# A change to a kernel

A Trainium2 kernel in raw Bass. Each change is traced through the code before it is run; then its result is given, and at the end why.

## The inputs

From the reference program:

~~~python
D_MODEL = 1024
BATCH = 1
SEQ = 512
DEPTH = 1
A_HEADS = 8
A_HEAD_DIM = 128
A_WIDTH = A_HEADS * A_HEAD_DIM
IDX_HEADS = 8
IDX_DIM = 64
TOPK_MAX = 256
Q_BLOCK = 64
B_HEADS = 8
B_KEY_DIM = 128
B_VAL_DIM = 128
B_QK_WIDTH = B_HEADS * B_KEY_DIM
B_V_WIDTH = B_HEADS * B_VAL_DIM
CONV_WIDTH = 4
CHUNK = 64
ROPE_THETA = 500000.0
ROPE_FRACTION = 4
EPS = 1e-6
SPLIT_SIZES = (A_WIDTH, A_WIDTH, A_WIDTH, A_WIDTH,
               IDX_HEADS * IDX_DIM, IDX_DIM, IDX_HEADS,
               B_QK_WIDTH, B_QK_WIDTH, B_V_WIDTH, B_V_WIDTH, B_HEADS, B_HEADS,
               D_MODEL, D_MODEL)
D_IN = 4 * A_WIDTH + IDX_HEADS * IDX_DIM + IDX_DIM + IDX_HEADS + 2 * B_QK_WIDTH + 2 * B_V_WIDTH + 2 * B_HEADS + 2 * D_MODEL
kernel_name = "hybrid_dsa_gdn_gated_merge_block"
_drawn_inputs = setup_inputs
def setup_inputs(seed: int = 0) -> dict:
    key = jax.random.key(seed)
    ks = jax.random.split(key, 20)
    nrm = jax.random.normal
    d = D_MODEL
    conv_ch = 2 * B_QK_WIDTH + B_V_WIDTH
    dt = jnp.exp(jax.random.uniform(ks[10], (DEPTH, B_HEADS), minval=np.log(1e-3), maxval=np.log(1e-1)))
    return {
        "x": nrm(ks[0], (BATCH, SEQ, d), jnp.float32),
        "c": nrm(ks[1], (BATCH, d), jnp.float32),
        "positions": (jnp.arange(SEQ, dtype=jnp.int32)[None, :]
                      + jax.random.randint(ks[2], (BATCH, 1), 0, 1024, dtype=jnp.int32)),
        "w_ada": nrm(ks[3], (DEPTH, d, 3 * d), jnp.float32) * (0.5 * d ** -0.5),
        "b_ada": nrm(ks[4], (DEPTH, 3 * d), jnp.float32) * 0.01,
        "pre_norm_gain": 1.0 + 0.05 * nrm(ks[5], (DEPTH, d), jnp.float32),
        "post_norm_gain": 1.0 + 0.05 * nrm(ks[6], (DEPTH, d), jnp.float32),
        "w_in": nrm(ks[7], (DEPTH, d, D_IN), jnp.float32) * d ** -0.5,
        "idx_k_ln_gain": 1.0 + 0.05 * nrm(ks[8], (DEPTH, IDX_DIM), jnp.float32),
        "idx_k_ln_bias": 0.02 * nrm(ks[9], (DEPTH, IDX_DIM), jnp.float32),
        "dn_conv_w": nrm(ks[11], (DEPTH, CONV_WIDTH, conv_ch), jnp.float32) * CONV_WIDTH ** -0.5,
        "dn_a_log": jnp.log(jax.random.uniform(ks[12], (DEPTH, B_HEADS), minval=1.0, maxval=16.0)),
        "dn_dt_bias": dt + jnp.log(-jnp.expm1(-dt)),
        "dn_norm_gain": 1.0 + 0.05 * nrm(ks[13], (DEPTH, B_VAL_DIM), jnp.float32),
        "w_a_out": nrm(ks[14], (DEPTH, A_WIDTH, d), jnp.float32) * A_WIDTH ** -0.5,
        "w_b_out": nrm(ks[15], (DEPTH, B_V_WIDTH, d), jnp.float32) * B_V_WIDTH ** -0.5,
        "w_o": nrm(ks[16], (DEPTH, d, d), jnp.float32) * d ** -0.5,
    }
def setup_inputs(seed=0):
    import zlib
    import numpy as np
    out = dict(_drawn_inputs(seed))
    spreads = {}
    factors = {'b_ada': 3.62, 'idx_k_ln_gain': 4.176, 'idx_k_ln_bias': 6.978, 'dn_norm_gain': 2.752}
    for name, (base, spread) in spreads.items():
        noise = np.random.default_rng([zlib.crc32(name.encode()), seed]).standard_normal(out[name].shape)
        drawn = base * np.exp(spread * noise) if base else spread * noise
        out[name] = __import__('jax').numpy.asarray(drawn.astype(out[name].dtype))
    for name, factor in factors.items():
        out[name] = (out[name] * factor).astype(out[name].dtype)
    return out
~~~

## The kernel

This version passes the check below. Parts that the changes do not touch are left out, as marked.

~~~python
from contextlib import ExitStack
import numpy as np
import concourse.bass as bass
from concourse import mybir
ALU = mybir.AluOpType
ACT = mybir.ActivationFunctionType
AX_X = mybir.AxisListType.X
F32 = mybir.dt.float32
F32R = mybir.dt.float32r
BF16 = mybir.dt.bfloat16
I32 = mybir.dt.int32
P = 128
D = 1024
S = 512
KT = D // P
NT = S // P
HEADS = 8
HD = 128
IDX_HEADS, IDX_DIM = 8, 64
TOPK = min(256, S // 4)
CONV = 4
THETA = 500000.0
EPS = 1e-6
AW = HEADS * HD
COL_AQ, COL_AK, COL_AV, COL_AZ = 0, AW, 2 * AW, 3 * AW
COL_IQ = 4 * AW
COL_IK = COL_IQ + IDX_HEADS * IDX_DIM
COL_BQ = COL_IK + IDX_DIM + IDX_HEADS
COL_BK, COL_BV, COL_BZ = COL_BQ + AW, COL_BQ + 2 * AW, COL_BQ + 3 * AW
COL_BETA = COL_BQ + 4 * AW
COL_GA = COL_BETA + 2 * HEADS
COL_GB = COL_GA + D
D_IN = COL_GB + D
N_SMALL = IDX_DIM + IDX_HEADS + 2 * HEADS
SM_IW, SM_BETA, SM_DECAY = IDX_DIM, IDX_DIM + IDX_HEADS, IDX_DIM + IDX_HEADS + HEADS
FILL = -1.0e38
TAKEN = -3.0e38
MASKED = -1.0e30
LEVELS = [1, 2, 4, 8, 16, 32, 64]
(C_ID, C_TRIU, C_LOW, C_TRIL, C_FILL, C_MASKED, C_ONES, C_NEG1LOW, C_NEG) = range(9)
N_CST = C_NEG + len(LEVELS)
R_CONV, R_GAIN, R_BADA, R_C = 0, CONV * 24, CONV * 24 + 8, CONV * 24 + 24
R2_LNG, R2_LNB, R2_NG = 0, 1, 2
U_SMALL, U_IQ, U_GATE, U_LOOP = 0, 1, 5, 13
Q_LOOP = 5
ITERS = 3 * 8
Q_OUT = Q_LOOP + 4 * ITERS
U_OUT = U_LOOP + 4 * ITERS
RING = 4
OUT_COLS = [0, 128, 384, 256, 512, 640, 896, 768]
ROUNDS = 16
# ... lines 52 to 74 left out
    def __init__(self, sem, steps, ahead=0):
        self.sem, self.steps, self.made, self.ahead = sem, list(steps), 0, ahead
        assert len(set(self.steps)) == len(self.steps)
    def at(self, step, h=0):
        return self.sem, (h + self.ahead) * len(self.steps) + (self.steps.index(step) + 1)
    def count_ahead(self, eng):
        eng.sem_inc(self.sem, self.ahead * len(self.steps))
    def inc(self, step):
        assert self.steps[self.made % len(self.steps)] == step, (step, self.steps[self.made % len(self.steps)])
        self.made += 1
        return self.sem, 1
def before_first(h):
    return isinstance(h, int) and h < 0
def build(nc, x, c, positions, w_ada, b_ada, pre_gain, post_gain, w_in, ln_gain, ln_bias, conv_w, a_log, dt_bias,
          norm_gain, w_a_out, w_b_out, w_o, cst_in, cols_in, out):
    with ExitStack() as ctx:
        program(nc, ctx, x, c, positions, w_ada, b_ada, pre_gain, post_gain, w_in, ln_gain, ln_bias, conv_w, a_log,
                dt_bias, norm_gain, w_a_out, w_b_out, w_o, cst_in, cols_in, out)
def program(nc, ctx, x, c, positions, w_ada, b_ada, pre_gain, post_gain, w_in, ln_gain, ln_bias, conv_w, a_log,
            dt_bias, norm_gain, w_a_out, w_b_out, w_o, cst_in, cols_in, out):
    cursor = [-(-nc.sbuf_base // 64) * 64]
    def place(name, shape, dt=F32, at=None):
        size = int(np.prod(shape[1:])) * (2 if dt == BF16 else 4)
        size = -(-size // 64) * 64
        if at is None:
            at = cursor[0]
            cursor[0] += size
        t = nc.alloc_sbuf_tensor_at(name, list(shape), dt, offset=at)
        ends[name] = at + size
        return t
# ... lines 105 to 115 left out
    gsc = place("gsc", [P, 10, NT, HEADS])
# ... lines 117 to 131 left out
    U = place("U", [P, 2, NT, P])
    vb = place("vb", [P, 2, NT, P])
    kd = place("kd", [P, 2, NT, P])
    intra = place("intra", [P, 2, NT, P])
    qe = place("qe", [P, 2, S])
    kbe = place("kbe", [P, 2, NT, P])
    zb_at = cursor[0]
    zb = place("zb", [P, 2, S])
    work0 = cursor[0]
    rows = place("rows", [P, 3, 3 + S + 1])
    y3 = place("y3", [P, 3, S])
    yy_at = cursor[0]
    yy = place("yy", [P, 2, NT, P])
    kn = place("kn", [P, NT, P])
    kT = place("kT", [P, S])
    E = place("E", [P, S])
    L = place("L", [P, NT, P])
    T = place("T", [P, NT, P])
    after_solve = cursor[0]
    zraw_at = cursor[0]
    zraw = place("zraw", [P, S])
    tz = place("tz", [P, S])
    wTn_at = cursor[0]
    wTn = place("wTn", [P, S])
    o_tok = place("o_tok", [P, NT, P])
    state = place("state", [P, P])
    vnew = place("vnew", [P, P])
# ... lines 159 to 165 left out
    sst = place("sst", [P, 2, 8])
# ... lines 167 to 169 left out
    cursor[0] = work0
# ... lines 171 to 176 left out
    cursor[0] = par0 + HEADS * S * 4
# ... lines 178 to 199 left out
    cursor[0] = par0
# ... lines 201 to 207 left out
    cursor[0] = yy_at
# ... lines 209 to 216 left out
    ps = ctx.enter_context(nc.psum_tensor("ps", [P, 8, S], F32))
    def bank(b):
        return ps[:, b, :]
    def tiles(ap):
        return ap.rearrange("p (i f) -> p i f", i=NT)
    ident, triu, ones = cst[:, C_ID, :], cst[:, C_TRIU, :], cst[:, C_ONES, :]
    def over_tiles(block):
        return cst[:, block:block + 1, :].to_broadcast([P, NT, P])
    G, GC, GL, BETA, EGC, EKD, EGL, BEGC, HBETA, TMP = range(10)
    def gh(slot, h, n=P):
        v = gsc[:, slot, :, bass.ds(h, 1)] if not isinstance(h, int) else gsc[:, slot, :, h:h + 1]
        return v.to_broadcast([P, NT, n]) if n > 1 else v
    def gcol(slot, h, i):
        return gsc[:, slot, i, bass.ds(h, 1)] if not isinstance(h, int) else gsc[:, slot, i, h:h + 1]
    def per_tile(ap, n=P):
        return ap.unsqueeze(2).to_broadcast([P, NT, n])
    def gflat(slot, h):
        return gh(slot, h, 1)
    def pcol_at(n, h):
        return pcol[:, 0, n + h:n + h + 1] if isinstance(h, int) else pcol[:, 0, bass.ds(h + n, 1)]
    def head_slot(buf, h):
        return buf[:, h, :]
    def blk(i):
        return slice(i * P, (i + 1) * P)
    def sem(name):
        return ctx.enter_context(nc.semaphore(name))
    def steps(name, names, ahead=0):
        return Steps(sem(name), names, ahead)
# ... lines 245 to 252 left out
    LV = LEVELS[1:]
# ... lines 254 to 266 left out
    idx_dve = steps("idx_dve", ["sm", "mu", "mus", "cent", "csq", "var", "iw", "z", "az", "kd0", "kd1", "beta", "sp1", "sp", "g"]
                    + [f"{a}{n}" for n in range(4) for a in ("sh", "ss")]
                    + ["kx", "ksh", "kss", "kcc", "kE", "kO", "gc", "dkd", "begc", "hbeta"] + [f"ad{n}" for n in range(4)]
                    + [f"s{hd}_{qt}" for hd in range(8) for qt in (1, 2, 3)]
                    + [f"{a}{qt}" for qt in (1, 2, 3) for a in ("tril", "fill")] + ["m0", "gb", "gp"])
# ... lines 272 to 276 left out
    solve_pe = steps("solve_pe", ["k", "q", "P", "v", "kn", "gram", "qk", "LT"]
                 + [f"{a}{s}" for s in LV for a in (("Z", "dU", "dT") if s < 64 else ("Z", "dU"))])
    solve_act = steps("solve_act", [f"k{i}" for i in range(NT)] + ["E"] + [f"q{i}" for i in range(NT)] + ["dec", "kT"])
    solve_dve = steps("solve_dve", ["kn", "y1", "yup", "ylo", "kbe", "kd", "vb", "L", "A", "T0", "T1", "U0", "U1"]
                  + [f"{a}{s}" for s in LV for a in (("Z", "U", "T") if s < 64 else ("Z", "U"))])
    solve_pool = steps("solve_pool", ["gbt", "msk", "rnk", "sbe", "skd", "mlow", "beta", "mup", "msq", "rnq", "qe"])
    scan_pe = steps("scan_pe", ["wT", "V0", "O0", "S0", "V1", "O1", "S1", "V2", "O2", "S2", "V3", "O3", "oT"], 1)
    scan_act = steps("scan_act", ["wTn", "o0", "o1", "o2", "o3", "so0", "so1", "so2", "so3"], 1)
    scan_dve = steps("scan_dve", ["vn0", "st0", "vn1", "st1", "vn2", "st2", "vn3", "on", "og"], 1)
    scan_pool = steps("scan_pool", ["r2", "ms", "ms2", "rs", "f"], 1)
    a_mask = steps("a_mask", ["m1", "m2", "m3"])
    a_act = steps("a_act", ["q", "k", "v", "z", "tanh"])
# ... lines 289 to 301 left out
    def passed(eng):
        eng.sem_inc(waits_passed, 1)
    def q_of(it, j):
        return Q_LOOP + 4 * it + j
    def raw_value(slot, round_):
        return (round_ + 1) * 16 + (16 if slot == 0 else 0)
# ... lines 308 to 327 left out
        def columns(w, col):
            return w.rearrange("(k p) n -> p k n", p=P)[:, :, bass.ds(col, P)]
# ... lines 330 to 346 left out
        def load(it, j, src):
            slot = (1 + j) % RING
            if isinstance(it, int) and it == 0:
                sp.wait_ge(*idx_pe.at(f"gate{4 + j}"))
            else:
                sp.wait_ge(lo_made, q_of(it, j) - RING + 1)
                passed(sp)
            sp.dma_start(raw[:, slot, :, :], src).then_inc(s_raw[slot], 16)
# ... lines 355 to 374 left out
    def _(pe):
        scan_pe.count_ahead(pe)
        def group(out_ap, terms):
            for n, (a, b) in enumerate(terms):
                mm = pe.matmul(out_ap, a, b, start=(n == 0), stop=(n == len(terms) - 1))
            return mm
        def project(q, slot, rhs_hi, rhs_lo, ks, m=P, bank_no=None, first_uses=0):
            out_ap = ps[0:m, bank_no, :]
            for k in ks:
                if k == 0:
                    pe.wait_ge(hi_made, q + 1)
                    pe.wait_ge(lo_made, q + 1)
                pe.matmul(out_ap, w_hi[:, slot, k, 0:m], rhs_hi(k), start=(k == 0), stop=False)
                pe.matmul(out_ap, w_hi[:, slot, k, 0:m], rhs_lo(k), start=False, stop=False)
                mm = pe.matmul(out_ap, w_lo[:, slot, k, 0:m], rhs_hi(k), start=False, stop=(k == KT - 1))
                if k == KT - 1:
                    mm.then_inc(unit_done, 1)
        def h_rhs(k):
            return h_hi[:, k, :]
        def hl_rhs(k):
            return h_lo[:, k, :]
        def ob_lo_rhs(k):
            return ob_lo[k // half][:, k % half, :]
        def part(it, rnd, rhs=(h_rhs, hl_rhs)):
            j, ks = rnd // 4, range(2 * (rnd % 4), 2 * (rnd % 4) + 2)
            b = (1 + j) % 2
            if rnd % 4 == 0:
                pe.wait_ge(bank_free[b], 2 * it + (Q_LOOP + j) // 2)
            project(q_of(it, j), (1 + j) % RING, rhs[0], rhs[1], ks, bank_no=b)
        EARLY = 4
# ... lines 405 to 408 left out
        def condition(ks):
            for k in ks:
                pe.wait_ge(s_ada[k], 16)
                for n in range(4):
                    mm = pe.matmul(bank(2 + n), cb[:, k, :], w_ada_sb[:, k, n * S:(n + 1) * S], start=(k == 0),
                                   stop=(k == KT - 1))
            return mm
# ... lines 416 to 418 left out
        XB = [0, 1, 6, 7]
# ... lines 420 to 428 left out
        def whole(q, m=P):
            if q >= 2:
                pe.wait_ge(bank_free[q % 2], q // 2)
            project(q, q % RING, h_rhs, hl_rhs, range(KT), m, q % 2)
# ... lines 433 to 469 left out
        def prepare(h, rnd):
            if rnd == 15:
                if before_first(h - 1):
                    pe.wait_ge(*idx_act.at("r7_3"))
                else:
                    pe.wait_ge(*solve_dve.at("T32", h - 1))
                for name, b, y in (("k", 5, 1), ("q", 4, 0)):
                    pe.wait_ge(*conv_dve.at(name + "s", h))
                    for i in range(NT):
                        mm = pe.transpose(ps[:, b, blk(i)], y3[:, y, blk(i)], ident)
                    mm.then_inc(*solve_pe.inc(name))
        def solve(h, par, rnd):
            if rnd == 0:
                pe.wait_ge(*solve_pool.at("gbt", h))
                for i in range(NT):
                    mm = pe.matmul(ps[:, 2, blk(i)], L[:, i, :], triu, start=True, stop=True)
                mm.then_inc(*solve_pe.inc("P"))
            elif rnd == 1:
                pe.wait_ge(*conv_dve.at("vs", h))
                if not before_first(h - 1):
                    pe.wait_ge(*solve_dve.at("U64", h - 1))
                for i in range(NT):
                    mm = pe.transpose(ps[:, 3, blk(i)], y3[:, 2, blk(i)], ident)
                mm.then_inc(*solve_pe.inc("v"))
                pe.wait_ge(*solve_dve.at("y1", h))
                pe.wait_ge(*solve_act.at("E", h))
                for i in range(NT):
                    mm = pe.transpose(ps[:, 2, blk(i)], kn[:, i, :], ident)
                mm.then_inc(*solve_pe.inc("kn"))
            elif rnd == 2:
                pe.wait_ge(*solve_act.at("kT", h))
                pe.wait_ge(*solve_dve.at("kd", h))
                for i in range(NT):
                    mm = pe.matmul(ps[:, 5, blk(i)], kT[:, blk(i)], kT[:, blk(i)], start=True, stop=True)
                mm.then_inc(*solve_pe.inc("gram"))
                for i in range(NT):
                    mm = pe.matmul(ps[:, 4, blk(i)], kT[:, blk(i)], y3[:, 0, blk(i)], start=True, stop=True)
                mm.then_inc(*solve_pe.inc("qk"))
            elif rnd == 3:
                pe.wait_ge(*solve_dve.at("L", h))
                pe.wait_ge(*solve_dve.at("vb", h))
                for i in range(NT):
                    mm = pe.transpose(ps[:, 3, blk(i)], L[:, i, :], ident)
                mm.then_inc(*solve_pe.inc("LT"))
            elif rnd % 2 == 0:
                s = LEVELS[rnd // 2 - 1]
                if s == 2:
                    pe.wait_ge(*solve_dve.at("A", h))
                    pe.wait_ge(*solve_dve.at("U1", h))
                else:
                    pe.wait_ge(*solve_dve.at(f"U{s // 2}", h))
                for i in range(NT):
                    mm = pe.matmul(ps[:, 2, blk(i)], L[:, i, :], U[:, par, i, :], start=True, stop=True)
                mm.then_inc(*solve_pe.inc(f"Z{s}"))
            if rnd % 2 == 1 and rnd >= 5:
                s = LEVELS[rnd // 2 - 1]
                pe.wait_ge(*solve_dve.at(f"Z{s}", h))
                pe.wait_ge(*solve_dve.at("T1" if s == 2 else f"T{s // 2}", h))
                for i in range(NT):
                    mm = pe.matmul(ps[:, 3, blk(i)], T[:, i, :], kn[:, i, :], start=True, stop=True)
                mm.then_inc(*solve_pe.inc(f"dU{s}"))
                if s < 64:
                    for i in range(NT):
                        mm = pe.matmul(ps[:, 4, blk(i)], kn[:, i, :], T[:, i, :], start=True, stop=True)
                    mm.then_inc(*solve_pe.inc(f"dT{s}"))
        def scan(h, par, rnd):
            if rnd == 0:
                pe.wait_ge(*solve_dve.at("U64", h))
                pe.wait_ge(*solve_dve.at("kbe", h))
                if before_first(h - 1):
                    pe.wait_ge(*idx_act.at("gate7"))
                else:
                    if not before_first(h - 1):
                        pe.wait_ge(*scan_dve.at("og", h - 1))
                for i in range(NT):
                    mm = pe.matmul(ps[:, 7, blk(i)], kbe[:, par, i, :], U[:, par, i, :], start=True, stop=True)
                mm.then_inc(*scan_pe.inc("wT"))
            elif 1 <= rnd <= 8 and rnd % 2 == 1:
                i = rnd // 2
                if i == 0:
                    if not before_first(h - 1):
                        pe.wait_ge(*scan_act.at("o3", h - 1))
                else:
                    pe.wait_ge(*scan_act.at(f"o{i - 1}", h))
                    pe.wait_ge(*scan_dve.at(f"st{i - 1}", h))
                mm = pe.matmul(ps[:, 6, 0:P], U[:, par, i, :], vb[:, par, i, :], start=True, stop=(i == 0))
                if i > 0:
                    if i == 1:
                        pe.wait_ge(*scan_act.at("wTn", h))
                    mm = pe.matmul(ps[:, 6, 0:P], wTn[:, blk(i)], state[:], start=False, stop=True)
                mm.then_inc(*scan_pe.inc(f"V{i}"))
            elif 1 <= rnd <= 8:
                i = rnd // 2 - 1
                pe.wait_ge(*scan_dve.at(f"vn{i}", h))
                if i == 0:
                    pe.wait_ge(*solve_pool.at("qe", h))
                    pe.wait_ge(*scan_act.at("wTn", h))
                if i > 0:
                    pe.matmul(ps[:, 6, P:2 * P], qe[:, par, blk(i)], state[:], start=True, stop=False)
                pe.matmul(ps[:, 6, P:2 * P], intra[:, par, i, :], vnew[:], start=(i == 0), stop=True).then_inc(
                    *scan_pe.inc(f"O{i}"))
                if i < NT - 1:
                    pe.matmul(ps[:, 7, 0:P], kd[:, par, i, :], vnew[:], start=True, stop=True).then_inc(
                        *scan_pe.inc(f"S{i}"))
            elif rnd == 12:
                pe.wait_ge(*scan_dve.at("on", h))
                for i in range(NT):
                    mm = pe.transpose(ps[:, 7, blk(i)], o_tok[:, i, :], ident)
                mm.then_inc(*scan_pe.inc("oT"))
        def attend(h, rnd):
            if rnd == 0:
# ... lines 581 to 610 left out
        for rnd in range(ROUNDS):
            prepare(0, rnd)
            part(0, rnd)
        for rnd in range(ROUNDS):
# ... lines 615 to 625 left out
        for rnd in range(ROUNDS):
# ... lines 627 to 629 left out
        for rnd in range(ROUNDS):
# ... lines 631 to 637 left out
        def mixed_part(it, rnd):
            j = rnd // 4
            if j >= 2 and rnd % 2 == 0 and isinstance(it, int):
                name, n = ("ob", "oa")[j - 2], rnd % 4 // 2
                pe.wait_ge(*parts_dve.at(f"{name}_lo{n}"))
            part(it, rnd, ((h_rhs, hl_rhs), (h_rhs, hl_rhs), (lambda k: ob_hi[:, k, :], ob_lo_rhs),
                           (lambda k: oa_hi[:, k, :], lambda k: oa_lo[:, k, :]))[j])
        for rnd in range(ROUNDS):
# ... lines 646 to 678 left out
    def _(act):
        scan_act.count_ahead(act)
        def split(q, slot, raw_at, n=P):
            act.wait_ge(s_raw[slot], raw_at)
            if isinstance(q, int) and q < RING:
                if q == 0:
                    act.wait_ge(*pro_act.at("cos"))
                    act.wait_ge(*pro_act.at("sinI"))
            else:
                act.wait_ge(unit_done, q - RING + 1)
            act.activation(w_hi[:, slot, :, 0:n], raw[:, slot, :, 0:n], ACT.Copy).then_inc(hi_made, 1)
        def split_ahead(it, rnd):
            if rnd % 4 == 1:
                j = rnd // 4 + 2
                slot = (1 + j) % RING
                split(q_of(it, j), slot, (it + (3 + (1 + j) // RING) + 1) * 16 + (16 if slot == 0 else 0))
        def arrived(it, j):
            act.wait_ge(unit_done, q_of(it, j) + 1)
        def proj_bank(j):
            return (1 + j) % 2
# ... lines 699 to 718 left out
        def take(q, out_ap, step, m=P):
            act.wait_ge(unit_done, q + 1)
            act.activation(out_ap, ps[0:m, q % 2, :], ACT.Copy).then_inc(*idx_act.inc(step))
        def freed(q, step):
            act.wait_ge(*idx_act.at(step))
            act.sem_inc(bank_free[q % 2], 1)
# ... lines 725 to 787 left out
            def tanh(name, j):
                act.wait_ge(*conv_dve.at(name + "3", h))
                if not before_first(h if name != "q" else h - 1):
                    act.wait_ge(*conv_dve.at("zs" if name == "q" else {"k": "qs", "v": "ks"}[name], h if name != "q" else h - 1))
                act.activation(tz[:], y3[:, j, :], ACT.Tanh, scale=0.5).then_inc(*conv_act.inc(f"tanh_{name}"))
# ... lines 793 to 810 left out
        def delta_z(h, rnd):
            if rnd == 1:
                unit(h, 3, "z")
                act.wait_ge(*conv_dve.at("vs", h))
                act.activation(tz[:], zraw[:], ACT.Tanh, scale=0.5).then_inc(*conv_act.inc("tanh_z"))
        def solve(h, par, rnd):
            if rnd == 0:
                act.wait_ge(*solve_pe.at("P", h))
                if not before_first(h - 1):
                    act.wait_ge(*solve_pool.at("qe", h - 1))
                act.activation(E[:], bank(2), ACT.Exp).then_inc(*solve_act.inc("E"))
                for i in range(NT):
                    act.activation(junk[:, (4 + i) * P:(5 + i) * P], ps[:, 4, blk(i)], ACT.Square,
                                   accum_out=st8[:, par, 4 + i:5 + i]).then_inc(*solve_act.inc(f"q{i}"))
                act.wait_ge(*solve_dve.at("ylo", h))
                act.activation(yy[:], yy[:], ACT.Exp).then_inc(*solve_act.inc("dec"))
            elif rnd == 1:
                act.wait_ge(*solve_pe.at("kn", h))
                act.activation(kT[:], bank(2), ACT.Copy).then_inc(*solve_act.inc("kT"))
        def scan(h, par, rnd):
            if rnd == 0:
                act.wait_ge(*scan_pe.at("wT", h))
                if not before_first(h - 1):
                    act.wait_ge(*scan_pe.at("V3", h - 1))
                act.activation(wTn[:], bank(7), ACT.Copy, scale=-1.0).then_inc(*scan_act.inc("wTn"))
            elif 1 <= rnd <= 8 and rnd % 2 == 0:
                i = rnd // 2 - 1
                act.wait_ge(*scan_pe.at(f"O{i}", h))
                if i == 0:
                    if not before_first(h - 1):
                        act.wait_ge(*scan_pe.at("oT", h - 1))
                act.activation(o_tok[:, i, :], ps[:, 6, P:2 * P], ACT.Copy).then_inc(*scan_act.inc(f"o{i}"))
            elif rnd == 9:
                act.wait_ge(*scan_act.at("o3", h))
                if not before_first(h - 1):
                    act.wait_ge(*scan_pool.at("f", h - 1))
                for i in range(NT):
                    act.activation(junk[:, (8 + i) * P:(9 + i) * P], o_tok[:, i, :], ACT.Square,
                                   accum_out=fo[:, 0, i:i + 1]).then_inc(*scan_act.inc(f"so{i}"))
        def attention_rows(h, rnd):
            targets = {4: (0, "q", qk[:, 0, :]), 8: (1, "k", qk[:, 1, :]), 12: (2, "v", vT[:]), 15: (3, "z", zraw[:])}
# ... lines 852 to 887 left out
        for rnd in range(ROUNDS):
            delta_rows(0, 0, rnd)
            split_ahead(0, rnd)
        for rnd in range(ROUNDS):
# ... lines 892 to 904 left out
        for rnd in range(ROUNDS):
# ... lines 906 to 910 left out
        for rnd in range(ROUNDS):
# ... lines 912 to 933 left out
        for rnd in range(ROUNDS):
# ... lines 935 to 958 left out
    def _(pool):
        scan_pool.count_ahead(pool)
        def split(q, slot, raw_at, n=P):
            pool.wait_ge(hi_made, q + 1)
            pool.tensor_tensor(w_lo[:, slot, :, 0:n], raw[:, slot, :, 0:n], w_hi[:, slot, :, 0:n].bitcast(F32),
                               ALU.subtract).then_inc(lo_made, 1)
        def split_ahead(it, rnd):
            if rnd % 4 == 1:
                j = rnd // 4 + 2
                split(q_of(it, j), (1 + j) % RING, None)
# ... lines 969 to 1005 left out
        split(5, 1, None)
        split(6, 2, None)
        def prepare(h, par, rnd):
            s1, s2 = sst[:, par, 0:4].unsqueeze(2), sst[:, par, 4:8].unsqueeze(2)
            rk = st8[:, par, 0:4]
            if rnd == 15:
                if before_first(h - 1):
                    pool.wait_ge(*idx_dve.at("gp"))
                else:
                    pool.wait_ge(*solve_pe.at("Z64", h - 1))
                pool.tensor_copy(L[:], gh(G, h)).then_inc(*solve_pool.inc("gbt"))
                pool.wait_ge(*solve_act.at("k3", h))
                pool.tensor_tensor(rk, rk, eps_k[:, 0:4], ALU.add).then_inc(*solve_pool.inc("msk"))
                pool.wait_ge(*solve_pool.at("msk", h))
                pool.tensor_tensor(rk, rk, nhalf[:, 0:4], ALU.pow).then_inc(*solve_pool.inc("rnk"))
                pool.wait_ge(*solve_pool.at("rnk", h))
                if not before_first(h - 1):
                    pool.wait_ge(*solve_dve.at("kd", h - 1))
                pool.tensor_tensor(s1, rk.unsqueeze(2), gflat(BEGC, h), ALU.mult).then_inc(*solve_pool.inc("sbe"))
                pool.tensor_tensor(s2, rk.unsqueeze(2), gflat(EKD, h), ALU.mult).then_inc(*solve_pool.inc("skd"))
        def solve(h, par, rnd):
            if rnd == 0:
                pool.wait_ge(*solve_act.at("dec", h))
                pool.tensor_tensor(yy[:, 0, :, :], yy[:, 0, :, :], over_tiles(C_LOW), ALU.mult).then_inc(
                    *solve_pool.inc("mlow"))
                pool.wait_ge(*solve_pool.at("mlow", h))
                pool.tensor_tensor(yy[:, 0, :, :], yy[:, 0, :, :], gh(BETA, h), ALU.mult).then_inc(
                    *solve_pool.inc("beta"))
                pool.tensor_tensor(yy[:, 1, :, :], yy[:, 1, :, :], over_tiles(C_TRIU), ALU.mult).then_inc(
                    *solve_pool.inc("mup"))
            elif rnd == 2:
                rq = st8[:, par, 4:8]
                pool.wait_ge(*solve_act.at("q3", h))
                pool.tensor_tensor(rq, rq, eps_k[:, 4:8], ALU.add).then_inc(*solve_pool.inc("msq"))
                pool.wait_ge(*solve_pool.at("msq", h))
                pool.tensor_tensor(rq, rq, nhalf[:, 4:8], ALU.pow).then_inc(*solve_pool.inc("rnq"))
                if not before_first(h - 2):
                    pool.wait_ge(*scan_pe.at("O3", h - 2))
                pool.tensor_tensor(qe[:, par, :], y3[:, 0, :], E[:], ALU.mult).then_inc(*solve_pool.inc("qe"))
        def scan(h, par, rnd):
            if rnd == 10:
                pool.wait_ge(*scan_act.at("so3", h))
                if not before_first(h - 1):
                    pool.wait_ge(*scan_dve.at("on", h - 1))
                pool.wait_ge(*solve_pool.at("rnq", h))
                rq = st8[:, par, 4:8]
                pool.tensor_tensor(fo[:, 1, :], rq, rq, ALU.mult).then_inc(*scan_pool.inc("r2"))
                pool.wait_ge(*scan_pool.at("r2", h))
                pool.tensor_tensor(fo[:, 1, :], fo[:, 1, :], fo[:, 0, :], ALU.mult).then_inc(*scan_pool.inc("ms"))
                pool.wait_ge(*scan_pool.at("ms", h))
                pool.tensor_tensor(fo[:, 1, :], fo[:, 1, :], eps_o[:], ALU.add).then_inc(
                    *scan_pool.inc("ms2"))
                pool.wait_ge(*scan_pool.at("ms2", h))
                pool.tensor_tensor(fo[:, 1, :], fo[:, 1, :], nhalf[:, 0:4], ALU.pow).then_inc(*scan_pool.inc("rs"))
                pool.wait_ge(*scan_pool.at("rs", h))
                pool.tensor_tensor(fo[:, 2, :], fo[:, 1, :], rq, ALU.mult).then_inc(*scan_pool.inc("f"))
        def rope(h, rnd):
            if rnd == 12:
                pool.wait_ge(*rope_dve.at("sh", h))
                pool.tensor_tensor(qk[0:32, :, :], qk[0:32, :, :], tab_cos[0:32, 0:1, :].to_broadcast([32, 2, S]),
                                   ALU.mult).then_inc(*rope_pool.inc("cc"))
        for rnd in range(ROUNDS):
            split_ahead(0, rnd)
            prepare(0, 0, rnd)
        for rnd in range(ROUNDS):
# ... lines 1071 to 1081 left out
        for rnd in range(ROUNDS):
# ... lines 1083 to 1086 left out
        for rnd in range(ROUNDS):
# ... lines 1088 to 1107 left out
    def _(dve):
# ... lines 1109 to 1205 left out
        dve.tensor_scalar(gsc[:, BETA, :, :], gsc[:, TMP, :, :], 0.5, 0.5, ALU.mult, ALU.add).then_inc(*idx_dve.inc("beta"))
# ... lines 1207 to 1234 left out
        dve.wait_ge(*idx_pe.at("gl"))
        dve.tensor_copy(gsc[:, GC:GL + 1, :, :].rearrange("p a i h -> p (a i h)"), ps[:, 4, 0:2 * NT * HEADS]).then_inc(
            *idx_dve.inc("gc"))
        dve.wait_ge(*idx_dve.at("gc"))
        dve.tensor_tensor(gsc[:, TMP, :, :], gsc[:, GL, :, :], gsc[:, GC, :, :], ALU.subtract).then_inc(*idx_dve.inc("dkd"))
        dve.wait_ge(*idx_act.at("egc"))
        dve.tensor_tensor(gsc[:, BEGC, :, :], gsc[:, BETA, :, :], gsc[:, EGC, :, :], ALU.mult).then_inc(
            *idx_dve.inc("begc"))
        dve.tensor_scalar(gsc[:, HBETA, :, :], gsc[:, BETA, :, :], 0.5, None, ALU.mult).then_inc(*idx_dve.inc("hbeta"))
        for n in range(4):
            dve.wait_ge(*idx_pool.at(f"cc{n}"))
# ... lines 1246 to 1273 left out
        def solve(h, par, rnd):
            if rnd == 0:
                dve.wait_ge(*solve_pe.at("k", h))
                dve.wait_ge(*solve_pool.at("rnk", h))
                if not before_first(h - 1):
                    dve.wait_ge(*solve_pe.at("dU64", h - 1))
                dve.tensor_tensor(kn[:], tiles(bank(5)), per_tile(st8[:, par, 0:4]), ALU.mult).then_inc(
                    *solve_dve.inc("kn"))
                dve.wait_ge(*solve_pe.at("P", h))
                dve.wait_ge(*solve_act.at("E", h))
                dve.tensor_tensor(yy[:, 0, :, :], tiles(bank(2)), gh(GC, h), ALU.subtract).then_inc(
                    *solve_dve.inc("y1"))
                dve.wait_ge(*solve_dve.at("y1", h))
                dve.tensor_scalar(yy[:, 1, :, :], yy[:, 0, :, :], 0.0, None, ALU.min).then_inc(*solve_dve.inc("yup"))
                dve.wait_ge(*solve_dve.at("yup", h))
                dve.tensor_scalar(yy[:, 0, :, :], yy[:, 0, :, :], 0.0, -1.0, ALU.max, ALU.mult).then_inc(
                    *solve_dve.inc("ylo"))
                if not before_first(h - 2):
                    dve.wait_ge(*scan_pe.at("O3", h - 2))
                dve.wait_ge(*solve_pool.at("skd", h))
                dve.tensor_tensor(kbe[:, par], tiles(bank(5)), per_tile(sst[:, par, 0:4]), ALU.mult).then_inc(
                    *solve_dve.inc("kbe"))
                dve.tensor_tensor(kd[:, par], tiles(bank(5)), per_tile(sst[:, par, 4:8]), ALU.mult).then_inc(
                    *solve_dve.inc("kd"))
            elif rnd == 1:
                dve.wait_ge(*solve_pe.at("v", h))
                dve.tensor_tensor(vb[:, par], tiles(bank(3)), gh(HBETA, h), ALU.mult).then_inc(*solve_dve.inc("vb"))
            elif rnd == 2:
                dve.wait_ge(*solve_pe.at("gram", h))
                dve.wait_ge(*solve_pool.at("beta", h))
                dve.tensor_tensor(L[:], tiles(bank(5)), yy[:, 0], ALU.mult).then_inc(*solve_dve.inc("L"))
                dve.wait_ge(*solve_pe.at("qk", h))
                dve.wait_ge(*solve_pool.at("mup", h))
                dve.tensor_tensor(intra[:, par], tiles(bank(4)), yy[:, 1], ALU.mult).then_inc(*solve_dve.inc("A"))
            elif rnd == 3:
                dve.wait_ge(*solve_dve.at("L", h))
                dve.tensor_tensor(T[:], L[:], over_tiles(C_NEG1LOW), ALU.mult).then_inc(*solve_dve.inc("T0"))
                dve.wait_ge(*solve_dve.at("T0", h))
                dve.tensor_tensor(T[:], T[:], over_tiles(C_ID), ALU.add).then_inc(*solve_dve.inc("T1"))
                dve.wait_ge(*solve_pe.at("LT", h))
                dve.tensor_tensor(U[:, par], tiles(bank(3)), over_tiles(C_NEG), ALU.mult).then_inc(*solve_dve.inc("U0"))
                dve.wait_ge(*solve_dve.at("U0", h))
                dve.tensor_tensor(U[:, par], U[:, par], over_tiles(C_ID), ALU.add).then_inc(*solve_dve.inc("U1"))
            elif rnd % 2 == 0 and rnd >= 4:
                s = LEVELS[rnd // 2 - 1]
                dve.wait_ge(*solve_pe.at(f"Z{s}", h))
                dve.tensor_tensor(kn[:], tiles(bank(2)), over_tiles(C_NEG + rnd // 2 - 1), ALU.mult).then_inc(
                    *solve_dve.inc(f"Z{s}"))
            elif rnd >= 5:
                s = LEVELS[rnd // 2 - 1]
                dve.wait_ge(*solve_pe.at(f"dU{s}", h))
                dve.tensor_tensor(U[:, par], U[:, par], tiles(bank(3)), ALU.add).then_inc(*solve_dve.inc(f"U{s}"))
                if s < 64:
                    dve.wait_ge(*solve_pe.at(f"dT{s}", h))
                    dve.tensor_tensor(T[:], T[:], tiles(bank(4)), ALU.add).then_inc(*solve_dve.inc(f"T{s}"))
        def scan(h, par, rnd):
            if 1 <= rnd <= 8 and rnd % 2 == 1:
                i = rnd // 2
                dve.wait_ge(*scan_pe.at(f"V{i}", h))
                dve.tensor_copy(vnew[:], ps[:, 6, 0:P]).then_inc(*scan_dve.inc(f"vn{i}"))
            elif 1 <= rnd <= 8 and rnd % 2 == 0 and rnd < 8:
                i = rnd // 2 - 1
                dve.wait_ge(*scan_pe.at(f"S{i}", h))
                if i == 0:
                    ins = dve.tensor_copy(state[:], ps[:, 7, 0:P])
                else:
                    dve.wait_ge(*scan_dve.at(f"st{i - 1}", h))
                    ins = dve.scalar_tensor_tensor(out=state[:], in0=state[:], scalar=gcol(EGL, h, i), in1=ps[:, 7, 0:P],
                                                   op0=ALU.mult, op1=ALU.add)
                ins.then_inc(*scan_dve.inc(f"st{i}"))
            elif rnd == 11:
                dve.wait_ge(*scan_pool.at("f", h))
                dve.scalar_tensor_tensor(out=o_tok[:], in0=o_tok[:], scalar=HD ** 0.5, in1=per_tile(fo[:, 2, :]),
                                         op0=ALU.mult, op1=ALU.mult).then_inc(*scan_dve.inc("on"))
            elif rnd == 13:
                dve.wait_ge(*scan_pe.at("oT", h))
                dve.scalar_tensor_tensor(out=head_slot(ob, h), in0=bank(7), scalar=small_cols[:, 44:45], in1=zb[:, par, :],
                                         op0=ALU.mult, op1=ALU.mult).then_inc(*scan_dve.inc("og"))
        def select(h, rnd):
            where = {2: (0, 0), 3: (0, 1), 4: (0, 2), 7: (1, 0), 11: (1, 1), 12: (1, 2)}
# ... lines 1354 to 1385 left out
        def gate_z(h, par, rnd):
            if rnd == 1:
                dve.wait_ge(*conv_act.at("tanh_z", h))
                if not before_first(h - 2):
                    dve.wait_ge(*scan_dve.at("og", h - 2))
                dve.scalar_tensor_tensor(out=zb[:, par, :], in0=tz[:], scalar=1.0, in1=zraw[:], op0=ALU.add,
                                         op1=ALU.mult).then_inc(*conv_dve.inc("zs"))
# ... lines 1393 to 1413 left out
        def attend(h, rnd):
# ... lines 1415 to 1435 left out
                    n = (qt + 1) * P
                    dve.tensor_scalar(prob[:, qt, 0:n], prob[:, qt, 0:n], amx[:, 3, qt:qt + 1], None, ALU.mult).then_inc(
                        *attend_dve.inc(f"p{qt}"))
            elif rnd == (13 if isinstance(h, int) and h == 0 else 8):
                dve.wait_ge(*attend_pe.at("pv", h))
                dve.wait_ge(*rope_dve.at("zs", h))
                if isinstance(h, int) and h == 0:
                    dve.wait_ge(*scan_dve.at("og", HEADS - 1))
                dve.scalar_tensor_tensor(out=head_slot(oa, h), in0=bank(3), scalar=0.5, in1=tz[:], op0=ALU.mult,
                                         op1=ALU.mult).then_inc(*attend_dve.inc("oa"))
        for rnd in range(ROUNDS):
            select(0, rnd)
            convolve(0, 0, rnd)
        for rnd in range(ROUNDS):
# ... lines 1450 to 1467 left out
        for rnd in range(ROUNDS):
# ... lines 1469 to 1472 left out
        for rnd in range(ROUNDS):
# ... lines 1474 to 1480 left out
        for rnd in range(10):
# ... lines 1482 to 1525 left out
NAMES = ["x", "c", "positions", "w_ada", "b_ada", "pre_norm_gain", "post_norm_gain", "w_in", "idx_k_ln_gain",
         "idx_k_ln_bias", "dn_conv_w", "dn_a_log", "dn_dt_bias", "dn_norm_gain", "w_a_out", "w_b_out", "w_o"]
def kernel(**inputs):
# ... lines 1529 to 1532 left out
    def add(name, a):
        a = np.ascontiguousarray(a)
        arrays[f"in_{name}"] = a
        args.append(nc.dram_tensor(f"in_{name}", a.shape, mybir.dt.from_np(a.dtype), kind="ExternalInput").ap())
    for name in NAMES:
        a = np.asarray(inputs[name])
        add(name, a if name in ("c", "positions") else a[0])
    for name, a in zip(("masks", "rotary"), constants()):
        add(name, a)
    args.append(nc.dram_tensor("out", (S, D), F32, kind="ExternalOutput").ap())
# ... lines 1543 to 1546 left out
~~~

## The check

Each version is built for the chip and then run in the instruction-level simulator with its race detector on. The run must end, and the outputs must be finite and agree with the reference within bounds. A version can fail by a data race, a semaphore race, a deadlock, NaN or inf, wrong values, a read of memory that it has not written, or a refusal by the build. The simulator fills memory that was never written with NaN and refuses most reads of bytes that still belong to an earlier tile.

## Change 1, to the kernel above

~~~diff
--- before.py
+++ after.py
@@ -134,7 +134,7 @@
     kd = place("kd", [P, 2, NT, P])
     intra = place("intra", [P, 2, NT, P])
     qe = place("qe", [P, 2, S])
-    kbe = place("kbe", [P, 2, NT, P])
+    kT = place("kT", [P, 2, S])
     zb_at = cursor[0]
     zb = place("zb", [P, 2, S])
     work0 = cursor[0]
@@ -143,7 +143,7 @@
     yy_at = cursor[0]
     yy = place("yy", [P, 2, NT, P])
     kn = place("kn", [P, NT, P])
-    kT = place("kT", [P, S])
+    resid = place("resid", [P, S])
     E = place("E", [P, S])
     L = place("L", [P, NT, P])
     T = place("T", [P, NT, P])
@@ -152,7 +152,7 @@
     zraw = place("zraw", [P, S])
     tz = place("tz", [P, S])
     wTn_at = cursor[0]
-    wTn = place("wTn", [P, S])
+    cursor[0] += S * 4
     o_tok = place("o_tok", [P, NT, P])
     state = place("state", [P, P])
     vnew = place("vnew", [P, P])
@@ -277,12 +277,12 @@
     solve_pe = steps("solve_pe", ["k", "q", "P", "v", "kn", "gram", "qk", "LT"]
                  + [f"{a}{s}" for s in LV for a in (("Z", "dU", "dT") if s < 64 else ("Z", "dU"))])
     solve_act = steps("solve_act", [f"k{i}" for i in range(NT)] + ["E"] + [f"q{i}" for i in range(NT)] + ["dec", "kT"])
-    solve_dve = steps("solve_dve", ["kn", "y1", "yup", "ylo", "kbe", "kd", "vb", "L", "A", "T0", "T1", "U0", "U1"]
+    solve_dve = steps("solve_dve", ["kn", "y1", "yup", "ylo", "kd", "vb", "L", "A", "T0", "T1", "U0", "U1"]
                   + [f"{a}{s}" for s in LV for a in (("Z", "U", "T") if s < 64 else ("Z", "U"))])
-    solve_pool = steps("solve_pool", ["gbt", "msk", "rnk", "sbe", "skd", "mlow", "beta", "mup", "msq", "rnq", "qe"])
-    scan_pe = steps("scan_pe", ["wT", "V0", "O0", "S0", "V1", "O1", "S1", "V2", "O2", "S2", "V3", "O3", "oT"], 1)
-    scan_act = steps("scan_act", ["wTn", "o0", "o1", "o2", "o3", "so0", "so1", "so2", "so3"], 1)
-    scan_dve = steps("scan_dve", ["vn0", "st0", "vn1", "st1", "vn2", "st2", "vn3", "on", "og"], 1)
+    solve_pool = steps("solve_pool", ["gbt", "msk", "rnk", "skd", "mlow", "beta", "mup", "msq", "rnq", "qe"])
+    scan_pe = steps("scan_pe", ["V0", "O0", "S0"] + [f"{a}{i}" for i in (1, 2, 3) for a in "KVOS" if (a, i) != ("S", 3)] + ["oT"], 1)
+    scan_act = steps("scan_act", ["o0", "o1", "o2", "o3", "so0", "so1", "so2", "so3"], 1)
+    scan_dve = steps("scan_dve", ["vn0", "st0"] + [f"{a}{i}" for i in (1, 2, 3) for a in ("re", "vn", "st") if (a, i) != ("st", 3)] + ["on", "og"], 1)
     scan_pool = steps("scan_pool", ["r2", "ms", "ms2", "rs", "f"], 1)
     a_mask = steps("a_mask", ["m1", "m2", "m3"])
     a_act = steps("a_act", ["q", "k", "v", "z", "tanh"])
@@ -500,10 +500,10 @@
                 pe.wait_ge(*solve_act.at("kT", h))
                 pe.wait_ge(*solve_dve.at("kd", h))
                 for i in range(NT):
-                    mm = pe.matmul(ps[:, 5, blk(i)], kT[:, blk(i)], kT[:, blk(i)], start=True, stop=True)
+                    mm = pe.matmul(ps[:, 5, blk(i)], kT[:, par, blk(i)], kT[:, par, blk(i)], start=True, stop=True)
                 mm.then_inc(*solve_pe.inc("gram"))
                 for i in range(NT):
-                    mm = pe.matmul(ps[:, 4, blk(i)], kT[:, blk(i)], y3[:, 0, blk(i)], start=True, stop=True)
+                    mm = pe.matmul(ps[:, 4, blk(i)], kT[:, par, blk(i)], y3[:, 0, blk(i)], start=True, stop=True)
                 mm.then_inc(*solve_pe.inc("qk"))
             elif rnd == 3:
                 pe.wait_ge(*solve_dve.at("L", h))
@@ -535,43 +535,37 @@
         def scan(h, par, rnd):
             if rnd == 0:
                 pe.wait_ge(*solve_dve.at("U64", h))
-                pe.wait_ge(*solve_dve.at("kbe", h))
                 if before_first(h - 1):
                     pe.wait_ge(*idx_act.at("gate7"))
                 else:
-                    if not before_first(h - 1):
-                        pe.wait_ge(*scan_dve.at("og", h - 1))
-                for i in range(NT):
-                    mm = pe.matmul(ps[:, 7, blk(i)], kbe[:, par, i, :], U[:, par, i, :], start=True, stop=True)
-                mm.then_inc(*scan_pe.inc("wT"))
-            elif 1 <= rnd <= 8 and rnd % 2 == 1:
-                i = rnd // 2
-                if i == 0:
-                    if not before_first(h - 1):
-                        pe.wait_ge(*scan_act.at("o3", h - 1))
-                else:
-                    pe.wait_ge(*scan_act.at(f"o{i - 1}", h))
-                    pe.wait_ge(*scan_dve.at(f"st{i - 1}", h))
-                mm = pe.matmul(ps[:, 6, 0:P], U[:, par, i, :], vb[:, par, i, :], start=True, stop=(i == 0))
-                if i > 0:
-                    if i == 1:
-                        pe.wait_ge(*scan_act.at("wTn", h))
-                    mm = pe.matmul(ps[:, 6, 0:P], wTn[:, blk(i)], state[:], start=False, stop=True)
-                mm.then_inc(*scan_pe.inc(f"V{i}"))
-            elif 1 <= rnd <= 8:
-                i = rnd // 2 - 1
+                    pe.wait_ge(*scan_dve.at("og", h - 1))
+                    pe.wait_ge(*scan_act.at("o3", h - 1))
+                pe.matmul(ps[:, 6, 0:P], U[:, par, 0, :], vb[:, par, 0, :], start=True, stop=True).then_inc(
+                    *scan_pe.inc("V0"))
+            elif rnd in (1, 4, 7, 10):
+                i = rnd // 3
                 pe.wait_ge(*scan_dve.at(f"vn{i}", h))
                 if i == 0:
                     pe.wait_ge(*solve_pool.at("qe", h))
-                    pe.wait_ge(*scan_act.at("wTn", h))
-                if i > 0:
+                else:
                     pe.matmul(ps[:, 6, P:2 * P], qe[:, par, blk(i)], state[:], start=True, stop=False)
                 pe.matmul(ps[:, 6, P:2 * P], intra[:, par, i, :], vnew[:], start=(i == 0), stop=True).then_inc(
                     *scan_pe.inc(f"O{i}"))
                 if i < NT - 1:
                     pe.matmul(ps[:, 7, 0:P], kd[:, par, i, :], vnew[:], start=True, stop=True).then_inc(
                         *scan_pe.inc(f"S{i}"))
-            elif rnd == 12:
+            elif rnd in (2, 5, 8):
+                i = rnd // 3 + 1
+                pe.wait_ge(*scan_dve.at(f"st{i - 1}", h))
+                pe.matmul(ps[:, 7, P:2 * P], kT[:, par, blk(i)], state[:], start=True, stop=True).then_inc(
+                    *scan_pe.inc(f"K{i}"))
+            elif rnd in (3, 6, 9):
+                i = rnd // 3
+                pe.wait_ge(*scan_dve.at(f"re{i}", h))
+                pe.wait_ge(*scan_act.at(f"o{i - 1}", h))
+                pe.matmul(ps[:, 6, 0:P], U[:, par, i, :], resid[:, 0:P], start=True, stop=True).then_inc(
+                    *scan_pe.inc(f"V{i}"))
+            elif rnd == 14:
                 pe.wait_ge(*scan_dve.at("on", h))
                 for i in range(NT):
                     mm = pe.transpose(ps[:, 7, blk(i)], o_tok[:, i, :], ident)
@@ -826,21 +820,18 @@
                 act.activation(yy[:], yy[:], ACT.Exp).then_inc(*solve_act.inc("dec"))
             elif rnd == 1:
                 act.wait_ge(*solve_pe.at("kn", h))
-                act.activation(kT[:], bank(2), ACT.Copy).then_inc(*solve_act.inc("kT"))
+                if not before_first(h - 2):
+                    act.wait_ge(*scan_pe.at("K3", h - 2))
+                act.activation(kT[:, par, :], bank(2), ACT.Copy).then_inc(*solve_act.inc("kT"))
         def scan(h, par, rnd):
-            if rnd == 0:
-                act.wait_ge(*scan_pe.at("wT", h))
-                if not before_first(h - 1):
-                    act.wait_ge(*scan_pe.at("V3", h - 1))
-                act.activation(wTn[:], bank(7), ACT.Copy, scale=-1.0).then_inc(*scan_act.inc("wTn"))
-            elif 1 <= rnd <= 8 and rnd % 2 == 0:
-                i = rnd // 2 - 1
+            if rnd in (1, 4, 7, 10):
+                i = rnd // 3
                 act.wait_ge(*scan_pe.at(f"O{i}", h))
                 if i == 0:
                     if not before_first(h - 1):
                         act.wait_ge(*scan_pe.at("oT", h - 1))
                 act.activation(o_tok[:, i, :], ps[:, 6, P:2 * P], ACT.Copy).then_inc(*scan_act.inc(f"o{i}"))
-            elif rnd == 9:
+            elif rnd == 11:
                 act.wait_ge(*scan_act.at("o3", h))
                 if not before_first(h - 1):
                     act.wait_ge(*scan_pool.at("f", h - 1))
@@ -1006,7 +997,7 @@
         split(5, 1, None)
         split(6, 2, None)
         def prepare(h, par, rnd):
-            s1, s2 = sst[:, par, 0:4].unsqueeze(2), sst[:, par, 4:8].unsqueeze(2)
+            s2 = sst[:, par, 4:8].unsqueeze(2)
             rk = st8[:, par, 0:4]
             if rnd == 15:
                 if before_first(h - 1):
@@ -1021,7 +1012,6 @@
                 pool.wait_ge(*solve_pool.at("rnk", h))
                 if not before_first(h - 1):
                     pool.wait_ge(*solve_dve.at("kd", h - 1))
-                pool.tensor_tensor(s1, rk.unsqueeze(2), gflat(BEGC, h), ALU.mult).then_inc(*solve_pool.inc("sbe"))
                 pool.tensor_tensor(s2, rk.unsqueeze(2), gflat(EKD, h), ALU.mult).then_inc(*solve_pool.inc("skd"))
         def solve(h, par, rnd):
             if rnd == 0:
@@ -1043,7 +1033,7 @@
                     pool.wait_ge(*scan_pe.at("O3", h - 2))
                 pool.tensor_tensor(qe[:, par, :], y3[:, 0, :], E[:], ALU.mult).then_inc(*solve_pool.inc("qe"))
         def scan(h, par, rnd):
-            if rnd == 10:
+            if rnd == 12:
                 pool.wait_ge(*scan_act.at("so3", h))
                 if not before_first(h - 1):
                     pool.wait_ge(*scan_dve.at("on", h - 1))
@@ -1238,8 +1228,8 @@
         dve.wait_ge(*idx_dve.at("gc"))
         dve.tensor_tensor(gsc[:, TMP, :, :], gsc[:, GL, :, :], gsc[:, GC, :, :], ALU.subtract).then_inc(*idx_dve.inc("dkd"))
         dve.wait_ge(*idx_act.at("egc"))
-        dve.tensor_tensor(gsc[:, BEGC, :, :], gsc[:, BETA, :, :], gsc[:, EGC, :, :], ALU.mult).then_inc(
-            *idx_dve.inc("begc"))
+        dve.scalar_tensor_tensor(out=gsc[:, BEGC, :, :], in0=gsc[:, BETA, :, :], scalar=-1.0, in1=gsc[:, EGC, :, :],
+                                 op0=ALU.mult, op1=ALU.mult).then_inc(*idx_dve.inc("begc"))
         dve.tensor_scalar(gsc[:, HBETA, :, :], gsc[:, BETA, :, :], 0.5, None, ALU.mult).then_inc(*idx_dve.inc("hbeta"))
         for n in range(4):
             dve.wait_ge(*idx_pool.at(f"cc{n}"))
@@ -1291,8 +1281,6 @@
                 if not before_first(h - 2):
                     dve.wait_ge(*scan_pe.at("O3", h - 2))
                 dve.wait_ge(*solve_pool.at("skd", h))
-                dve.tensor_tensor(kbe[:, par], tiles(bank(5)), per_tile(sst[:, par, 0:4]), ALU.mult).then_inc(
-                    *solve_dve.inc("kbe"))
                 dve.tensor_tensor(kd[:, par], tiles(bank(5)), per_tile(sst[:, par, 4:8]), ALU.mult).then_inc(
                     *solve_dve.inc("kd"))
             elif rnd == 1:
@@ -1327,12 +1315,17 @@
                     dve.wait_ge(*solve_pe.at(f"dT{s}", h))
                     dve.tensor_tensor(T[:], T[:], tiles(bank(4)), ALU.add).then_inc(*solve_dve.inc(f"T{s}"))
         def scan(h, par, rnd):
-            if 1 <= rnd <= 8 and rnd % 2 == 1:
-                i = rnd // 2
+            if rnd in (0, 3, 6, 9):
+                i = rnd // 3
                 dve.wait_ge(*scan_pe.at(f"V{i}", h))
                 dve.tensor_copy(vnew[:], ps[:, 6, 0:P]).then_inc(*scan_dve.inc(f"vn{i}"))
-            elif 1 <= rnd <= 8 and rnd % 2 == 0 and rnd < 8:
-                i = rnd // 2 - 1
+            elif rnd in (2, 5, 8):
+                i = rnd // 3 + 1
+                dve.wait_ge(*scan_pe.at(f"K{i}", h))
+                dve.scalar_tensor_tensor(out=resid[:, 0:P], in0=ps[:, 7, P:2 * P], scalar=gcol(BEGC, h, i), in1=vb[:, par, i, :],
+                                         op0=ALU.mult, op1=ALU.add).then_inc(*scan_dve.inc(f"re{i}"))
+            elif rnd in (1, 4, 7):
+                i = rnd // 3
                 dve.wait_ge(*scan_pe.at(f"S{i}", h))
                 if i == 0:
                     ins = dve.tensor_copy(state[:], ps[:, 7, 0:P])
@@ -1341,11 +1334,11 @@
                     ins = dve.scalar_tensor_tensor(out=state[:], in0=state[:], scalar=gcol(EGL, h, i), in1=ps[:, 7, 0:P],
                                                    op0=ALU.mult, op1=ALU.add)
                 ins.then_inc(*scan_dve.inc(f"st{i}"))
-            elif rnd == 11:
+            elif rnd == 13:
                 dve.wait_ge(*scan_pool.at("f", h))
                 dve.scalar_tensor_tensor(out=o_tok[:], in0=o_tok[:], scalar=HD ** 0.5, in1=per_tile(fo[:, 2, :]),
                                          op0=ALU.mult, op1=ALU.mult).then_inc(*scan_dve.inc("on"))
-            elif rnd == 13:
+            elif rnd == 14:
                 dve.wait_ge(*scan_pe.at("oT", h))
                 dve.scalar_tensor_tensor(out=head_slot(ob, h), in0=bank(7), scalar=small_cols[:, 44:45], in1=zb[:, par, :],
                                          op0=ALU.mult, op1=ALU.mult).then_inc(*scan_dve.inc("og"))
@@ -1436,7 +1429,7 @@
                     n = (qt + 1) * P
                     dve.tensor_scalar(prob[:, qt, 0:n], prob[:, qt, 0:n], amx[:, 3, qt:qt + 1], None, ALU.mult).then_inc(
                         *attend_dve.inc(f"p{qt}"))
-            elif rnd == (13 if isinstance(h, int) and h == 0 else 8):
+            elif rnd == (14 if isinstance(h, int) and h == 0 else 8):
                 dve.wait_ge(*attend_pe.at("pv", h))
                 dve.wait_ge(*rope_dve.at("zs", h))
                 if isinstance(h, int) and h == 0:
~~~

### Trace

1. Hunks in order.
   - Placement: `kbe` becomes `kT [P,2,S]`, the old `kT` becomes `resid [P,S]`, and `wTn` becomes a hole of `S * 4` bytes.
   - Step lists: `kbe`, `sbe`, `wT` and `wTn` go; `K1..K3` and `re1..re3` come.
   - PE: gram and qk read `kT[:, par]`. The scan is rewritten on banks 6 and 7.
   - ACT: `kT` is written by parity behind `K3` of h-2, and the output copies move.
   - Pool: `sbe` is dropped and the scan moves to round 12.
   - DVE: `BEGC` is negated, the `kbe` write is dropped, `re` is added, and "on", "og" and the first "oa" move to rounds 13, 14 and 14.

2. Step order on PE. Rounds 0..10 give V0 | O0,S0 | K1 | V1 | O1,S1 | K2 | V2 | O2,S2 | K3 | V3 | O3, then oT at 14. The list expands to V0,O0,S0,K1,V1,O1,S1,K2,V2,O2,S2,K3,V3,O3,oT: 15 names, the same order.
   - DVE gives vn0,st0,re1,vn1,st1,re2,vn2,st2,re3,vn3,on,og, which matches its list.
   - ACT gives o0..o3 then so0..so3, which matches.
   - `ahead=1` now adds 15, 8 and 12. V0 of head 0 sits at 16, and `count_ahead` uses the same list length. The counts agree.

3. Arithmetic. The old form was U^T vb - (U^T kbe)^T state, with kbe = k * rk * BEGC. The new `kT` is the transpose of normalised `kn`, so K_i = kn_i state, and `re` forms -beta*exp(gc)*K_i + vb. `V` then multiplies by U^T. These are equal. `BEGC` has no other printed reader once `sbe` is gone. For tile 0 the state is zero, so V0 = U^T vb. The values hold.

4. Operand legality. `re` reads PSUM bank 7 as `in0`, a [P,1] SBUF scalar and the SBUF `vb`. That is a single PSUM tensor input. The two SBUF inputs all start at partition 0, in one quadrant. `K` writes 128 fp32 columns inside one bank. Nothing is illegal here.

5. Bank collisions in the scan. Does K1 on bank 7 columns 128..255 meet DVE's read of columns 0..127? `pe.wait_ge(*scan_dve.at(f"st{i - 1}", h))` stands before K. The next S follows vn_i, V_i and re_i, so re's read is over. On bank 6, V_i waits `o{i-1}`, and O_i waits `vn{i}`. For the next head V0 waits `og` and `o3`. No two engines overlap there.

6. Reuse of small buffers.
   - `resid` is rewritten by re2 only after K2, which follows st1, S1, vn1 and V1, so V1's read is done.
   - `state` is rewritten after S_i, behind both readers on PE, whose matmuls complete in program order.
   - `vb[par]` for h+2 is written after DVE waits `O3` of h, past re3.
   - `kT[par]` for h+2 waits `K3` of h, and PE's gram and qk reads precede K3.
   All four close on printed lines.

7. Can the new rounds deadlock? Every PE wait on DVE or ACT refers to an earlier round: re1 at 2 for V1 at 3, st0 at 1 for K1 at 2, o0 at 1 for V1 at 3, "on" at 13 for oT at 14. DVE and ACT wait on PE in the same round or an earlier one. Solve has the same direction: y1 comes from round 0 and L from round 2. The oa branch moves to 14, together with `og`. Whether another branch of `attend` catches round 14 is in left-out lines. No cycle is visible.

8. Space. Par region: `kbe` held 2*4*128*4 = 4096 bytes and `kT` holds 2*512*4 = 4096. `resid` holds the old 2048, and the hole keeps 2048. All later addresses are unchanged.

9. Overlays. Does anything reuse bytes now live longer? `cursor[0] = yy_at` starts a second set of buffers over yy, kn, old kT, E, L, T. These end at `after_solve`: 4096 + 5*2048 = 14336 bytes. Everything there used to be dead once a head's solve ended, since the scan read none of it: it read, among others, par buffers and the buffers past `after_solve` (`wTn`, `o_tok`, `state`, `vnew`). `resid` now sits at yy_at+6144..8191 and is written by re1..re3 and read by V1..V3 during the scan.

10. Does another tenant run beside the last scan? The first attention head has `dve.wait_ge(*scan_dve.at("og", HEADS - 1))` in its oa step, at round 14, beside og at 14. So attention of head 0 shares rounds with the scan of head 7. Its query/key rows (2*2048 bytes), vT (2048) and, if `prob` is 4*512 fp32, 8192 more come to exactly 14336 bytes, the solve region's size. The shapes and placements of those buffers are in left-out lines, so the fit is an inference. `attention_rows` writes q at round 4, k at 8 and v at 12. `attend` writes later buffers, and its printed oa wait on `og` comes only at its end.

11. Would an old wait protect `resid`? Waits guarding that region had to cover only solve steps of head 7, such as `U64`. No hunk adds a wait on `re3` or `V3` of head 7 to any attention writer. The only attention edit moves oa from 13 to 14. The freed `wTn` bytes past `after_solve` were scan-lifetime space, yet `resid` was put in solve-lifetime space.

12. The same question applies to the par `kT`. Its slot used to be read only at round 0 of the scan and is now read through K3 at round 8. `cursor[0] = par0 + HEADS * S * 4` may overlay that area too, but the tenants are left out. This adds risk without proof.

13. Weighing. The scan's chain, counts, banks and values hold. The riskiest access is `resid` in head 7's scan, in bytes that the attention overlay most likely owns by then, with no ordering edge added. A write there by another engine, unordered with DVE's `re` or PE's `V`, would be reported as a data race before any comparison of values. The forecast is a data race, with doubt because the overlay's contents are not printed.

Verdict before the run: it fails with a data race (chance of passing: 36 in 100).

### Result

The version passed the check. It also gave the right result on a Trainium2 chip.

## Why change 1 passed

A near version failed with a data race:

~~~text
PsumBankConflict: PSUM bank conflict (core 0): PE WRITE(ps) and the earlier Activation READ(ps) both use PSUM bank 6, partitions 0-31, and nothing orders them: the earlier instruction is Activation instruction #125 and engine PE is only synchronized with Activation instructions through #123.
Prior Instruction I-3645 : ACT Activation wait:S[scan_pe]>=R[Activation_tmp_3642] out=[dt.float32@o_tok_85_set+128:[[512, 128], [1, 128]]] in=[dt.float32@ps_set+3200:[[4096, 128], [1, 128]], 0, 1, 0] func=ActivationFunctionType.Copy  update:S[scan_act]++1
[cut]
~~~

From that version to this one:

~~~diff
--- before.py
+++ after.py
@@ -549,5 +549,4 @@
                     pe.wait_ge(*solve_pool.at("qe", h))
                 else:
-                    pe.wait_ge(*scan_act.at(f"o{i - 1}", h))
                     pe.matmul(ps[:, 6, P:2 * P], qe[:, par, blk(i)], state[:], start=True, stop=False)
                 pe.matmul(ps[:, 6, P:2 * P], intra[:, par, i, :], vnew[:], start=(i == 0), stop=True).then_inc(
@@ -564,4 +563,5 @@
                 i = rnd // 3
                 pe.wait_ge(*scan_dve.at(f"re{i}", h))
+                pe.wait_ge(*scan_act.at(f"o{i - 1}", h))
                 pe.matmul(ps[:, 6, 0:P], U[:, par, i, :], resid[:, 0:P], start=True, stop=True).then_inc(
                     *scan_pe.inc(f"V{i}"))
@@ -1430,5 +1430,5 @@
                     dve.tensor_scalar(prob[:, qt, 0:n], prob[:, qt, 0:n], amx[:, 3, qt:qt + 1], None, ALU.mult).then_inc(
                         *attend_dve.inc(f"p{qt}"))
-            elif rnd == (13 if isinstance(h, int) and h == 0 else 8):
+            elif rnd == (14 if isinstance(h, int) and h == 0 else 8):
                 dve.wait_ge(*attend_pe.at("pv", h))
                 dve.wait_ge(*rope_dve.at("zs", h))
~~~

The tightest place is bank 6 of the scan. PE writes `V{i}` to `ps[:, 6, 0:P]`, and ACT reads the previous output from `ps[:, 6, P:2 * P]`. The columns differ but the bank and partitions are the same. The rule that decides it stands in the message ("both use PSUM bank 6 ... and nothing orders them") and in the Trainium skill's PSUM page, by which disjoint columns of one bank and quadrant still collide.

This version puts `pe.wait_ge(*scan_act.at(f"o{i - 1}", h))` directly before the `V{i}` matmul. In the near version it stood only in the O branch, after `V{i}` in PE's queue. The wait on `re{i}` does not replace it for every `i`: the chain S, st, K, re by itself never passes ACT's copy.

The message's read is at `ps_set+3200` = 6*512 + 128 and its output at `o_tok_85_set+128`, so it is `o1`. The unnamed PE write is likely `V2`. Why `o1` is reported and not `o0` against `V1`, the message does not show.

O_i stays safe without its own wait, since PE has already passed the same wait before `V{i}`. In the kernel before the change, that wait also stood ahead of V. The same placement on bank 6 held there. This version ran right on the chip; the near version on a chip is not run.

The third hunk of the repair, `13` to `14` in the oa branch, has nothing to do with this message. In both versions DVE makes `og` at round 14, and the first oa waits for `og` of head 7. If both calls stand in one loop of rounds, as the old code's use of 13 for both suggests, an oa at round 13 would make DVE wait for a step later in its own queue. That would be a deadlock. The loop is left out and no run shown reports this, so it is inferred.

The trace in hindsight. Steps 10 and 11 went wrong, and step 13 forecast from them. Step 10 built a tenant list for the `yy_at` overlay by making sizes add up to 14336, with `prob` guessed. Step 13 then raised this to "most likely owns". Nothing printed places an attention writer on `resid`, and the run found no race there. A matching total shows neither placement nor missing order.

Step 11 also took the space past `after_solve` as scan-lifetime space that attention avoids. The printed code marks `wTn_at = cursor[0]` and keeps `cursor[0] += S * 4` after `wTn` is gone, which suggests that those bytes may be overlaid too, so the contrast had no ground.

Step 5 was right and held the real reason: "V_i waits `o{i-1}`". Step 13 passed over it and named `resid` as the riskiest access. The printed pair, `ps[:, 6, 0:P]` written by PE and `ps[:, 6, P:2 * P]` read by ACT, deserved that place. The counts in step 2 and the bytes in step 8 recount correctly.

Step 3 reached the right result but wrote one transpose too many. The old `wT` matmul gives kbe^T U, and the matmul with `wTn` as its stationary operand transposes that back, so the old form is U^T vb - (U^T kbe) state. Step 7 noted that oa moves to 14 with `og`, but not that DVE waits there for its own step, so that oa must not stand before `og` in DVE's queue.

To carry over. When a scan is re-pipelined so that PE writes one half of a PSUM bank while ACT drains the other half, check that the wait on the drain precedes the first PE write to that bank, whichever columns it uses. Do not forecast a race from an overlay whose tenants are guessed from a size that happens to fit.
